# A change to a kernel

A Trainium2 kernel in raw Bass. Each change is traced through the code before it is run; then its result is given, and at the end why.

## The inputs

From the reference program:

~~~python
D_MODEL = 1024
BATCH = 1
SEQ = 1024
DEPTH = 1
CTX_LEN = 256
GRID_W = 64
N_MOD = 6
EPS = 1e-6
GLA_HEADS = 4
GLA_DK = 64
GLA_DV = 128
GLA_LR = 16
GLA_TAU = 16.0
GLA_CHUNK = 64
ML_HEADS = 4
ML_DH = 128
ML_CHUNK = 64
CONV_K = 3
N_GROUPS = 4
EXP_PER_GROUP = 8
N_EXPERTS = N_GROUPS * EXP_PER_GROUP
TOP_K = 2
D_EXPERT = 512
MOE_BLOCK = 128
GLA_QK_W = GLA_HEADS * GLA_DK
GLA_V_W = GLA_HEADS * GLA_DV
ML_W = ML_HEADS * ML_DH
MIX_W = GLA_V_W + ML_W
IN_SPLITS = (GLA_QK_W, GLA_QK_W, GLA_V_W, GLA_V_W, 2 * GLA_LR, 2 * ML_W, ML_W, ML_W, 2 * ML_HEADS, 2 * ML_HEADS)
IN_W = sum(IN_SPLITS)
MIX_WIDTH = 512
N_BRANCH = 4
MLA_HEADS = 8
QK_NOPE = 64
QK_ROPE = 32
V_HEAD = 64
Q_LORA = 384
KV_LORA = 256
ROPE_THETA = 10000.0
Q_BLOCK = 128
POOL_WINDOWS = (2, 4, 8, 16)
POOL_GROUP = MIX_WIDTH // 4
SSD_HEADS = 8
SSD_HEADDIM = 64
SSD_GROUPS = 2
SSD_STATE = 64
SSD_CHUNK = 128
CONV_WIDTH = 4
SSD_XBC = SSD_HEADS * SSD_HEADDIM + 2 * SSD_GROUPS * SSD_STATE
LRU_BLOCKS = 8
def setup_inputs(seed=0):
    out = dict(first_inputs(seed))
    for name, value in second_inputs(seed + 1).items():
        if name != "x":
            out[name + "_2"] = value
    return out
def setup_inputs(seed=0):
    import zlib
    import numpy as np
    out = dict(_drawn_inputs(seed))
    spreads = {}
    factors = {'ml_conv_b': 8.0,
     'ml_i_b': 8.0,
     'ml_norm_g': 3.014,
     'router_group_b': 3.49,
     'router_expert_b': 4.253,
     'q_norm_2': 8.0,
     'kv_norm_2': 8.0,
     'ssd_conv_b_2': 48.168,
     'ssd_d_2': 39.336,
     'lru_conv_b_2': 12.986,
     'lru_b_a_2': 200.0,
     'lru_b_i_2': 64.0,
     'g_ple_2': 200.0,
     'pool_scale_2': 5.961,
     'ssd_dt_bias_2': 64.0,
     'ssd_a_log_2': 8.0,
     'ssd_norm_2': 8.0,
     'lru_w_a_2': 2.925,
     'g_mlp_2': 3.628}
    for name, (base, spread) in spreads.items():
        noise = np.random.default_rng([zlib.crc32(name.encode()), seed]).standard_normal(out[name].shape)
        drawn = base * np.exp(spread * noise) if base else spread * noise
        out[name] = __import__('jax').numpy.asarray(drawn.astype(out[name].dtype))
    for name, factor in factors.items():
        out[name] = (out[name] * factor).astype(out[name].dtype)
    return out
~~~

## The kernel

This version passes the check below. Parts that the changes do not touch are left out, as marked.

~~~python
import math
from contextlib import ExitStack
import numpy as np
import concourse.bass as bass
from concourse import mybir
F32 = mybir.dt.float32
I32 = mybir.dt.int32
F32R = mybir.dt.float32r
U32 = mybir.dt.uint32
ALU = mybir.AluOpType
ACT = mybir.ActivationFunctionType
AX = mybir.AxisListType
P = 128
D = 1024
KD = D // P
SEQ, CTX = 1024, 256
TOT = CTX + SEQ
EPS = 1e-6
CH = 128
NCC, NCX = CTX // CH, SEQ // CH
NCH = NCC + NCX
GRID_W = 64
NEG = -1e30
BANK = 512
NE, NG, EG, DE = 32, 4, 8, 512
# ... lines 26 to 38 left out
    def sb(self, name, shape, dt=F32):
        return self.stack.enter_context(self.nc.sbuf_tensor(f"{self.name}_{name}", shape, dt, align_bytes=ALIGN if dt == F32R else 32))
    def ps(self, name, shape=(P, BANK)):
        return self.stack.enter_context(self.nc.psum_tensor(f"{self.name}_{name}", list(shape), F32))
    def sem(self, name):
        self.used.append(self.nc.alloc_semaphore(f"{self.name}_{name}"))
        return self.used[-1]
    def sems(self, name, n):
        return [self.sem(f"{name}{i}") for i in range(n)]
class Steps:
    def __init__(self, eng, sem, n=0):
        self.eng, self.sem, self.n = eng, sem, n
    def then(self, ins):
        ins.then_inc(self.sem, 1)
        self.n = self.n + 1
        self.eng.wait_ge(self.sem, self.n)
# ... lines 55 to 96 left out
ML_H, ML_D = 4, 128
ORDER = [list(range(NCH)), list(range(NCC - 1, -1, -1)) + list(range(NCH - 1, NCC - 1, -1))]
# ... lines 99 to 102 left out
class Head:
    NT, SLABS, RING = 2 * KD, 4, 3
    PIECES = [(0, BANK), (BANK, BANK), (2 * BANK, CTX)]
    def __init__(self, nc, s, q, A, C, hh, hl, banks):
        self.nc, self.A, self.C, self.h, self.mod = nc, A, C, (hh, hl), C["mod"]
        self.cs, self.bias = s.sb("cs", [P, KD, 2]), s.sb("bias", [P, 6 * KD])
        self.x = q.sb("x", [P, KD, TOT])
        self.w, self.rows = [q.sb(f"w{j}", [P, 4 * BANK]) for j in range(self.RING)], q.sb("rows", [2, self.NT * P])
# ... lines 111 to 113 left out
        self.pm, self.ps, self.slab = banks[0], banks[1:4], banks[4:8]
# ... lines 115 to 118 left out
        self.moved, self.turned = s.sem("h_moved"), s.sem("h_turned")
# ... lines 120 to 134 left out
        S = self.nc.scalar
# ... lines 136 to 157 left out
        mm_ = self.nc.tensor.matmul
# ... lines 159 to 171 left out
            mm = self.nc.tensor.transpose(self.pm[:, 2 * n:2 * n + 2], self.rows[:, n * P:(n + 1) * P], self.C["ident"][0:2, 0:2])
        mm.then_inc(self.turned, 1)
    def vector(self, dve):
        V, st = self.nc.vector, Steps(dve, self.own)
# ... lines 176 to 229 left out
class Inputs:
    def __init__(self, nc, s, A, R, hh, hl, banks):
        self.nc, self.A, self.R, self.h, self.banks = nc, A, R, (hh, hl), banks
# ... lines 233 to 237 left out
        self.filled, self.begun, self.taken, self.rounded, self.turned, self.placed = (
            s.sem("z_" + n) for n in ("filled", "begun", "taken", "rounded", "turned", "placed"))
        self.w_in, self.split, self.used, self.stored = s.sems("w_in", 2), s.sems("split", 2), s.sems("used", 2), s.sems("z_stored", 3)
        self.made = self.moved = 0
        self.first = len(self.pieces) - sum(map(sum, MEMORY_FILLS))
        self.bank = [i % 3 if i < self.first else i % 2 for i in range(len(self.pieces))]
        self.modulated, self.reduced, self.biased = s.sem("z_modulated"), s.sem("z_reduced"), s.sem("z_biased")
        self.quarters = self.sums = 0
        self.rows = [i for i, p in enumerate(self.pieces) if Z_V <= p[0] < Z_MQK or Z_MV <= p[0] < Z_G]
# ... lines 247 to 270 left out
    def multiply(self, pe, count=1):
        for i in range(self.made, min(self.made + count, len(self.pieces))):
            n, a, m, last = self.pieces[i]
            j = n % 2
            pe.wait_ge(self.split[j], n // 2 + 1)
            earlier = [x for x in range(i) if self.bank[x] == self.bank[i]]
            if earlier:
                pe.wait_ge(self.taken, earlier[-1] + 1)
            if n == 0:
                self.head.ready(pe, i)
            out = self.banks[self.bank[i]][:, 0:m]
            for k in range(KD):
                part = slice(k * P, (k + 1) * P)
                mm = product3(self.nc, out, (self.high[j][:, part], self.low[j][:, part]), (self.h[0][:, k, a:a + m], self.h[1][:, k, a:a + m]), k == 0, k == KD - 1)
            mm.then_inc(self.used[j] if last else self.begun, 1)
            self.made += 1
    def rest(self, i):
        return self.A["ada_w"][Head.SLABS + i // 4][:, i % 4 * D:(i % 4 + 1) * D]
    def modulate(self, dve, count):
        for i in range(self.quarters, min(self.quarters + count, N_REST)):
            n, s = N_Z + i, i // 4
            dve.wait_ge(self.w_in[n % 2], 16 * (n // 2 + 1))
            if i % 4 == 0 and s >= 2:
                dve.wait_ge(self.reduced, s - 1)
            for x in range(2):
                k, w, acc = i % 4 * 2 + x, self.raw[n % 2][:, x * BANK:(x + 1) * BANK], self.acc[s % 2][:]
                dve.wait_ge(self.modulated, 2 * i + x)
                if k == 0:
                    self.nc.vector.tensor_scalar(acc, w, self.head.cs[:, k, 0:1], None, ALU.mult).then_inc(self.modulated, 1)
                else:
                    self.nc.vector.scalar_tensor_tensor(acc, w, self.head.cs[:, k, 0:1], acc, ALU.mult, ALU.add).then_inc(self.modulated, 1)
            self.quarters += 1
# ... lines 303 to 309 left out
    def bias(self, dve, out):
# ... lines 311 to 313 left out
    def arrived(self, eng, i):
        n, a, m, last = self.pieces[i]
# ... lines 316 to 319 left out
    def take(self, act, count, to=None):
        S = self.nc.scalar
        for i in range(self.moved, min(self.moved + count, len(self.pieces))):
            n, a, m, last = self.pieces[i]
            src = self.banks[self.bank[i]][:, 0:m]
            self.arrived(act, i)
            if i in self.slot:
                use = [x for x in self.slot if self.slot[x] == self.slot[i] and x < i]
                if use and max(use) in self.rows:
                    act.wait_ge(self.turned, self.rows.index(max(use)) + 1)
                if use and max(use) in self.out:
                    act.wait_ge(self.stored[self.slot[i]], 16 * sum(x in self.out for x in use))
                S.activation(self.ob[self.slot[i]][:, 0:m], src, ACT.Copy).then_inc(self.taken, 1)
            else:
                dst = to(n, a, m)
                for x, (d, lo, hi) in enumerate(dst):
                    ins = S.activation(d, src[:, lo:hi] if len(d.shape) == 2 else src[:, lo:hi].rearrange("p (r c) -> p r c", c=GRID_W), ACT.Copy)
                ins.then_inc(self.taken, 1)
            self.moved += 1
    def store(self, sp, n):
        for i, (tile, a, m, last) in enumerate(self.pieces):
            if tile == n:
                sp.wait_ge(self.taken, i + 1)
                sp.dma_start(self.R["z_g"][self.gate_of(n)][:, a - CTX:a - CTX + m], self.ob[self.slot[i]][:, 0:m]).then_inc(self.stored[self.slot[i]], 16)
    def turn(self, pe, bank, ident):
        x = self.turns
        i = self.rows[x]
        n, a, m, last = self.pieces[i]
# ... lines 348 to 354 left out
    def place(self, act, bank, v):
        x = self.places
        n, a, m, last = self.pieces[self.rows[x]]
        head = n - Z_V if n < Z_MQK else n - Z_MV
        act.wait_ge(self.turned, x + 1)
        self.nc.scalar.activation(v[:, a // P:(a + m) // P, head, 0:P], bank[:, 0:m].rearrange("p (c t) -> p c t", t=P), ACT.Copy).then_inc(self.placed, 1)
        self.places += 1
class Embedding:
    UNITS = 2 * KD
    def __init__(self, nc, s, A, R, Z, hs, mem):
        self.nc, self.A, self.R, self.Z, self.mem, self.raw = nc, A, R, Z, mem, mem.emb_raw
        self.high, self.low = ([hs[:, x, k, 0:D] for k in range(4)] for x in range(2))
        self.arrived, self.rounded, self.split, self.made, self.taken = (s.sem("e_" + n) for n in ("arrived", "rounded", "split", "made", "taken"))
        self.stored = s.sems("e_stored", 3)
        self.multiplied = self.moved = 0
# ... lines 370 to 376 stand in the diff
                pool.wait_ge(self.split, i)
            pool.dma_start(raw if i < 2 else raw.rearrange("p (n c) -> p n c", n=4), part).then_inc(self.arrived, 16)
            if i == 0:
                self.Z.arrived(pool, len(self.Z.pieces) - 1)
            pool.wait_ge(self.arrived, 16 * (i + 1))
# ... lines 382 to 384 left out
    def multiply(self, pe, count):
        for m in range(self.multiplied, min(self.multiplied + count, self.UNITS)):
            n, c = divmod(m, 2)
            if m == 0:
                pe.wait_ge(self.split, 4)
                pe.wait_ge(self.Z.taken, len(self.Z.pieces))
            if m >= 2:
                pe.wait_ge(self.taken, m - 1)
            cut = slice(c * BANK, (c + 1) * BANK)
            for k in range(2):
                w = slice((n % 4 * 2 + k) * P, (n % 4 * 2 + k + 1) * P)
                x = 2 + n // 4
                mm = product3(self.nc, self.Z.banks[m % 2][:], (self.high[x][:, w], self.low[x][:, w]), (self.high[k][:, cut], self.low[k][:, cut]), k == 0, k == 1)
            mm.then_inc(self.made, 1)
            self.multiplied += 1
    def take(self, act, count):
        for m in range(self.moved, min(self.moved + count, self.UNITS)):
            n, c = divmod(m, 2)
            j = m % 3
            if m < 3:
                act.wait_ge(self.Z.stored[j], 16 * sum(self.Z.slot[i] == j for i in self.Z.out))
            else:
                act.wait_ge(self.stored[j], 16 * (m // 3))
            act.wait_ge(self.made, m + 1)
            self.nc.scalar.activation(self.Z.ob[j][:], self.Z.banks[m % 2][:], ACT.Copy).then_inc(self.taken, 1)
            act.wait_ge(self.taken, m + 1)
            act.dma_start(self.R["pw"][n][:, c * BANK:(c + 1) * BANK], self.Z.ob[j][:]).then_inc(self.stored[j], 16)
            self.moved += 1
# ... lines 413 to 415 left out
class GridConv:
    TILES, QUERIES, ROWS = 8, 4, SEQ // GRID_W
    def __init__(self, nc, s, q, A, R, w, b):
        self.nc, self.A, self.R, self.w, self.b = nc, A, R, w, b
# ... lines 420 to 422 left out
        self.consts, self.zeroed, self.summed, self.own, self.gated, self.stored = (
            s.sem("c_" + n) for n in ("consts", "zeroed", "summed", "own", "gated", "stored"))
        self.steps = 0
# ... lines 426 to 441 left out
        V, j, rows = self.nc.vector, n % 2, self.ROWS
        st = Steps(dve, self.own, self.steps)
# ... lines 444 to 458 left out
        self.steps = st.n
    def gate(self, act, n):
        act.wait_ge(self.summed, n + 1)
        cut = slice(0 if n >= self.QUERIES else CTX, TOT)
# ... lines 463 to 465 left out
class Linear:
# ... lines 467 to 471 left out
        self.nc, self.A, self.R, self.Z, self.pa, self.pk, self.pst, self.C = nc, A, R, Z, pa, pk, pst, C
# ... lines 473 to 479 left out
            self.state, self.mid, self.o = t.sb("state", [P, 4, GLA_DV]), t.sb("mid", [P, 4, GLA_DV]), t.sb("o", [P, 2, GLA_H, GLA_DV])
# ... lines 481 to 504 left out
        V, st = self.nc.vector, Steps(dve, self.own)
# ... lines 506 to 545 left out
        S, u = self.nc.scalar, self.u
# ... lines 547 to 551 left out
        S, g, u, f = self.nc.scalar, self.g, self.u, self.f
# ... lines 553 to 569 left out
    def span(self, n, d):
        return slice(ORDER[d][n] * CH, (ORDER[d][n] + 1) * CH)
    def step_tensor(self, pe, n, fills):
        mm_, pa, pk, pst = self.nc.tensor.matmul, self.pa, self.pk, self.pst
# ... lines 574 to 576 left out
        if i >= 0:
            if i:
                pe.wait_ge(self.o_taken, 2 * i)
            for d in range(2):
                for h in range(GLA_H):
                    r, at = slice(64 * (h % 2), 64 * (h % 2) + 64), (2 * d + h // 2) * CH
# ... lines 583 to 586 left out
            mm = self.nc.tensor.transpose(pk[:, q * CH:(q + 1) * CH], self.qk[q // 2][:, 2 + q % 2, self.span(n, q // 2)], self.C["ident"][:])
        mm.then_inc(self.kt_done, 1)
        self.Z.multiply(pe, fills[0])
        if i >= 0:
            pe.wait_ge(self.masked, i * 2 + 2)
            pe.wait_ge(self.mid_done, i + 1)
            for d in range(2):
                for h in range(GLA_H):
                    r, at = slice(64 * (h % 2), 64 * (h % 2) + 64), (2 * d + h // 2) * CH
# ... lines 596 to 605 left out
    def step_vector(self, dve, n, between):
        V = self.nc.vector
        st = Steps(dve, self.own, self.done + 3 * n)
# ... lines 609 to 627 left out
        V.tensor_tensor(self.state[:], self.state[:], self.mid[:], ALU.add).then_inc(self.stated, 1)
        dve.wait_ge(self.stated, n + 2)
    def kt_scalar(self, act, n):
        act.wait_ge(self.kt_done, n + 1)
        act.wait_ge(self.stepped, n)
        self.nc.scalar.activation(self.kt[:], self.pk[:].rearrange("p (q t) -> p q t", t=CH), ACT.Copy).then_inc(self.kt_taken, 1)
    def o_scalar(self, act, n):
# ... lines 635 to 637 left out
        act.wait_ge(self.o_done, i + 1)
        if i:
            act.wait_ge(self.o_stored, 32 * i)
        for x in range(2):
            self.nc.scalar.activation(self.o[:, :, x::2, :], self.pa[:, x].rearrange("p (d h e) -> p d h e", d=2, h=2), ACT.Copy).then_inc(self.o_taken, 1)
        act.wait_ge(self.o_taken, 2 * i + 2)
        for d in range(2):
            at = self.chunk(n, d) - NCC
            act.dma_start(self.R["og"][d, at * CH:(at + 1) * CH, :], self.o[:, d].rearrange("p h e -> p (h e)")).then_inc(self.o_stored, 16)
    def over(self, eng):
        eng.wait_ge(self.o_stored, 32 * NCX)
        eng.wait_ge(self.conv.stored, 16 * self.conv.TILES)
        eng.wait_ge(self.stated, NCH + 1)
class Memory:
    W = ML_D + 1
    def __init__(self, nc, s, q, A, R, Z, banks, C, earlier):
# ... lines 654 to 677 stand in the diff
        sp.wait_ge(self.zeroed, 2)
        for d in range(2):
            r = slice(32 * d, 32 * d + 4)
            sp.dma_start(self.ig[r, :], self.R["z_small"][4 * d:4 * d + 4, :]).then_inc(self.got, 16)
            sp.dma_start(self.fg[r, :], self.R["z_small"][32 + 4 * d:36 + 4 * d, :]).then_inc(self.got, 16)
        sp.dma_start(self.ib[:], self.A["ml_i_b"]).then_inc(self.got, 16)
        sp.dma_start(self.fb[:], self.A["ml_f_b"]).then_inc(self.got, 16)
    def gates_vector(self, dve):
        V, st = self.nc.vector, Steps(dve, self.own)
        ig, fg, t, unit = self.ig, self.fg, self.t, self.unit
        self.earlier.over(dve)
        V.memset(self.v[:, :, :, ML_D:], 1.0).then_inc(self.fourth, 1)
        V.memset(ig[:], 0.0).then_inc(self.zeroed, 1)
        V.memset(fg[:], 0.0).then_inc(self.zeroed, 1)
        st.then(V.memset(unit[:], 1.0))
        dve.wait_ge(self.got, 96)
        st.then(V.tensor_scalar(fg[:], fg[:], self.fb[:], None, ALU.add))
        st.then(V.scalar_tensor_tensor(t[:], fg[:], -1.0, fg[:], ALU.mult, ALU.min))
        dve.wait_ge(self.exped, 2)
        st.then(V.scalar_tensor_tensor(fg[:], fg[:], 0.0, t[:], ALU.min, ALU.subtract))
        seg = [[(slice(0, 4), slice(0, TOT), None)],
               [(slice(32, 36), slice(CTX - 1, None, -1), None), (slice(32, 36), slice(TOT - 1, CTX - 1, -1), 0)]]
        st.then(V.memset(t[:], 0.0))
        for d in range(2):
            for r, c, first in seg[d]:
                st.then(V.tensor_tensor_scan(out=t[r, c], data0=unit[r, c], data1=fg[r, c],
                                             initial=0.0 if first is None else t[r, 0:1], op0=ALU.mult, op1=ALU.add))
        st.then(V.tensor_scalar(ig[:], ig[:], self.ib[:], None, ALU.add))
        st.then(V.tensor_tensor(ig[:], ig[:], t[:], ALU.subtract))
        st.then(V.memset(fg[:], 0.0))
        for d in range(2):
            for r, c, first in seg[d]:
                st.then(V.tensor_tensor_scan(out=fg[r, c], data0=ig[r, c], data1=ig[r, c],
# ... lines 711 to 721 stand in the diff
        S.activation(self.t[:], self.t[:], ACT.Exp).then_inc(self.exped, 1)
# ... lines 723 to 733 stand in the diff
            n = min(8, 2 * NCH - 8 * b)
# ... lines 735 to 740 stand in the diff
    def late(self, n, d):
# ... lines 742 to 765 stand in the diff
            if n in REDUCED:
# ... lines 767 to 779 stand in the diff
                    pe.wait_ge(self.q_in[d], i + 1)
# ... lines 781 to 812 stand in the diff
            act.dma_start(self.R["om"][d, self.late(n, d), :], self.o[:, d].rearrange("p h e -> p (h e)")).then_inc(self.stored[d], 16)
    def vector(self, dve):
        V, H, W = self.nc.vector, ML_H, self.W
        heads = lambda x: x.rearrange("p (h t) -> p h t", h=H)
        three = lambda x: x[:, 0:3 * W].rearrange("p (h t) -> p h t", t=W)
# ... lines 818 to 862 stand in the diff
                dve.wait_ge(self.den_read, 3 * i + 3)
                st.then(V.scalar_tensor_tensor(self.den[:], self.den[:], -1.0, self.den[:], ALU.mult, ALU.max))
                for d in range(2):
                    st.then(V.tensor_tensor(self.den[:, d], self.den[:, d], self.cols[:, NCH + ORDER[d][n], d], ALU.max))
                st.then(V.reciprocal(self.den[:], self.den[:]))
                for d in range(2):
                    if i:
# ... lines 870 to 891 stand in the diff
        pa, pk, pst = s.ps("pa", [P, 2, BANK]), s.ps("pk"), s.ps("pst", [P, 2, BANK])
        blank = s.sb("blank", [P, P])
        Z = Inputs(nc, s, A, R, hs[:, 0], hs[:, 1], [s.ps(f"z{j}") for j in range(3)])
        constants = Linear.constants(s)
        with Stage(nc, "hd") as q:
# ... lines 897 to 899 left out
        with Stage(nc, "ml") as q:
            mem = Memory(nc, s, q, A, R, Z, [pa[:, 0], pa[:, 1], pst[:, 0], pst[:, 1], pk[:], Z.banks[2][:]], C, lin)
        mem.emb = emb = Embedding(nc, s, A, R, Z, hs, mem)
        turned = [pst[:, 0], pst[:, 1]]
        lin_v = lin.v[:].rearrange("p c (h e) -> p c h e", h=GLA_H)
        with nc.Block() as block:
            @block.sync
            def _(sp):
# ... lines 908 to 912 left out
                for n in range(N_Z):
# ... lines 914 to 916 left out
                    if n == 2:
                        sp.wait_ge(C["blanked"], 1)
                        sp.dma_start(R["yrows"][NE * SLOT:NBLK * SLOT, :].rearrange("(p b) (x n) -> p (b x) n", p=P, n=P),
                                     blank[:].unsqueeze(1).broadcast_to([P, KD * (NBLK - NE), P])).then_inc(C["cleared"], 16)
                        sp.dma_start(R["slots"].rearrange("(p b c) n -> p b (c n)", p=P, b=10),
                                     blank[:, 0:80].bitcast(I32).unsqueeze(1).broadcast_to([P, 10, 80])).then_inc(C["cleared"], 16)
# ... lines 923 to 1026 left out
class Bridge:
    H, NO, NW, NB, NT, NU = 8, 3, 3, 2, 3, 2 * KD
    def __init__(self, nc, A, R, C):
        self.nc, self.A, self.R, self.C, self.mod = nc, A, R, C, C["mod"]
# ... lines 1031 to 1039 left out
        self.rows_in = [m.sb(f"rows_in{j}", [P, D]) for j in range(2)]
# ... lines 1041 to 1045 left out
        self.hot, self.both, self.cum = s.sb("hot", [P, NCX, 2, NE]), s.sb("both", [P, NCX, NE]), s.sb("cum", [P, NCX, NE])
# ... lines 1047 to 1081 left out
        A, R = self.A, self.R
# ... lines 1083 to 1183 left out
        T, C, mod = self.nc.tensor, self.C, self.mod
# ... lines 1185 to 1295 left out
        S = self.nc.scalar
# ... lines 1297 to 1423 left out
        V, mod, H = self.nc.vector, self.mod, self.H
        st = Steps(dve, self.own)
        heads = lambda x: x.rearrange("p (h e) -> p h e", h=H)
# ... lines 1427 to 1675 left out
        px, py, pg, pu, pt = s.ps("px", [P, 2 * BANK]), s.ps("py", [P, 2 * BANK]), s.ps("pg"), s.ps("pu"), s.ps("pt")
        carry = s.sb("carry", [P, 1])
        idx_in, scattered, stored = s.sem("idx_in"), s.sem("scattered"), s.sems("stored", 2)
        (carried, rounded, left, used, turned, xh_done, xl_done, silu, hid_done, h_turned, hh_done, hl_done, taken) = (s.sem(n) for n in (
            "carried", "rounded", "left", "used", "turned", "xh_done", "xl_done", "silu", "hid_done", "h_turned", "hh_done", "hl_done", "taken"))
# ... lines 1681 to 1732 left out
                        mm = nc.tensor.transpose(px[:, k * P:(k + 1) * P], x[j][:, k * P:(k + 1) * P], C["ident"][:])
# ... lines 1734 to 1744 left out
                        mm = nc.tensor.transpose(pt[:, k * P:(k + 1) * P], hid[:, k * P:(k + 1) * P], C["ident"][:])
# ... lines 1746 to 1888 left out
SH, SHD, SDN = 8, 64, 64
# ... lines 1890 to 1896 left out
        self.nc, self.A, self.R, self.C, self.h, self.gains = nc, A, R, C, (high, rest), gains
# ... lines 1898 to 1906 left out
        self.got, self.x_in = s.sems("j_got", self.NR), s.sems("j_x_in", 4)
# ... lines 1908 to 1917 left out
        cut = slice(q * 2 * P, (q + 1) * 2 * P)
# ... lines 1919 to 1924 left out
    def store(self, sp):
        for k in range(KD):
            sp.wait_ge(self.ended, k + 1)
            sp.dma_start(self.R["xa"][k], self.x[:, k, :]).then_inc(self.stored, 16)
        self.over(sp)
# ... lines 1930 to 1954 left out
        V, st = self.nc.vector, Steps(dve, self.own)
        at = lambda t: slice(t * P, (t + 1) * P)
# ... lines 1957 to 2026 left out
        S = self.nc.scalar
# ... lines 2028 to 2062 left out
        T, C = self.nc.tensor, self.C
# ... lines 2064 to 2110 left out
        self.nc, self.R, self.h, self.total, self.banks = nc, R, h, 2 * N_UG, banks
        self.W = Weights(nc, s, A["w_ug"], D, N_UG)
        self.ob = [s.sb(f"ob{j}", [P, SEQ]) for j in range(2)]
        self.begun, self.taken, self.stored = s.sem("begun"), s.sem("u_taken"), s.sems("u_stored", 2)
# ... lines 2115 to 2123 left out
        W, g, j = self.W, self.nc.gpsimd, n % 2
# ... lines 2125 to 2148 left out
    def multiply(self, pe, count=1):
        for m in range(self.made, min(self.made + count, self.total)):
            if m >= self.AHEAD:
                self.unit(pe, m)
            self.made += 1
# ... lines 2154 to 2159 left out
    def take(self, act, count=1):
        for m in range(self.moved, min(self.moved + count, self.total)):
            n, c = divmod(m, 2)
            if c:
                act.wait_ge(self.W.used[n % 2], n // 2 + 1)
            else:
                act.wait_ge(self.begun, n + 1)
                if n >= 2:
                    act.wait_ge(self.stored[n % 2], n // 2 * 16)
            self.nc.scalar.activation(self.ob[n % 2][:, c * BANK:(c + 1) * BANK], self.banks[m % len(self.banks)][:], ACT.Copy).then_inc(self.taken, 1)
            self.moved += 1
    def store(self, sp, n):
        sp.wait_ge(self.taken, 2 * n + 2)
        dst = self.R["u"][n] if n < N_U else self.R["gates"][n - N_U]
        sp.dma_start(dst, self.ob[n % 2][:]).then_inc(self.stored[n % 2], 16)
# ... lines 2175 to 2180 left out
        self.got, self.angled, self.own, self.done = s.sem("r_got"), s.sem("r_angled"), s.sem("r_own"), s.sem("r_done")
# ... lines 2182 to 2188 left out
        V, st, cosf, sinf = self.nc.vector, Steps(dve, self.own), self.cos, self.sin
# ... lines 2190 to 2213 left out
        self.nc, self.A, self.R, self.F, self.ps = nc, A, R, F, banks
# ... lines 2215 to 2220 left out
        (self.got, self.convd, self.summed, self.gated, self.ready, self.own, self.stored, self.done, self.act_own, self.gelued) = (
            s.sem("l_" + n) for n in ("got", "convd", "summed", "gated", "ready", "own", "stored", "done", "act_own", "gelued"))
# ... lines 2223 to 2308 left out
    def store(self, act, n):
        act.wait_ge(self.done, n + 1)
        act.dma_start(self.R["y"][12 + n], self.g[n][:]).then_inc(self.stored, 16)
# ... lines 2312 to 2601 left out
class Attention:
    QB = SEQ // P
    SCALE = (NOPE + ROPE) ** -0.5
# ... lines 2605 to 2771 left out
        def take(parts):
            nonlocal begun
            begun += parts
            F.take(act, made + begun // 2 - F.moved)
# ... lines 2776 to 3041 left out
class Tail:
    NB, NW, NHID, NPW = 6, 3, KD + 1, 8
# ... lines 3044 to 3163 left out
    def scalar(self, act):
# ... lines 3165 to 3173 left out
        for u, (kind, c, q, n) in enumerate(self.units):
            b, cut = self.banks[self.place[u] % self.NB], slice(c * BANK, (c + 1) * BANK)
# ... lines 3176 to 3206 left out
    def vector(self, dve):
# ... lines 3208 to 3222 left out
        def scale(j, k):
            at = self.x[:, k, j % 2 * BANK:(j % 2 + 1) * BANK]
# ... lines 3225 to 3236 left out
        def remainder(j, k):
            cut = slice(j % 2 * BANK, (j % 2 + 1) * BANK)
            dve.wait_ge(self.h_high, j * KD + k + 1)
            V.tensor_tensor(self.h[1][:, k, cut], self.y[k % 2][:], self.h[0][:, k, cut].bitcast(F32), ALU.subtract).then_inc(self.h_low, 1)
        for u, (kind, c, q, n) in enumerate(self.units):
            b, at, i = self.banks[self.place[u] % self.NB], self.x[:, n, c * BANK:(c + 1) * BANK], self.rank[u]
# ... lines 3243 to 3254 left out
            if kind == self.EMB:
# ... lines 3256 to 3260 left out
                V.tensor_tensor(at, at, self.sg[i % 2][:], ALU.add).then_inc(self.added, 1)
# ... lines 3262 to 3276 left out
def tail(nc, A, R, C, out, high, rest, gains):
    with Stage(nc, "t") as s:
        T = Tail(nc, s, A, R, C, out, high, rest, gains)
        with nc.Block() as block:
# ... lines 3281 to 3287 left out
            def _(pe):
                T.tensor(pe)
            @block.scalar
            def _(act):
                T.scalar(act)
# ... lines 3293 to 3299 stand in the diff
    R = {k: nc.dram_tensor(k, shape, F32, kind="Internal").ap() for k, shape in SCRATCH.items()}
    R["slots"] = nc.dram_tensor("slots", ((NBLK + 2) * SLOT, 16), I32, kind="Internal").ap()
    with Stage(nc, "all") as s:
        C = {k: s.sb(k, shape, dt) for k, shape, dt in (
            ("keep", [P, 2, P], I32), ("cut", [P, 2, P], F32), ("cutq", [P, P], F32), ("ident", [P, P], F32),
            ("earlier", [P, P], F32))}
        load(nc, "consts", [(t[:], A[k]) for k, t in C.items()])
        C["ones"], C["mod"], C["dest"], C["wt"] = s.sb("ones", [P, P]), s.sb("mod", [P, 6 * KD, 2]), s.sb("dest", [P, NCX, 2], I32), s.sb("wt", [P, NCX, 2])
        filled = s.sem("filled")
# ... lines 3309 to 3323 left out
def lay_out(I):
# ... lines 3325 to 3332 left out
    q, k, v, g, lr, mqk, mv, mo, mi, mf = np.split(w, np.cumsum([256, 256, 512, 512, 32, 1024, 512, 512, 8]), axis=1)
# ... lines 3334 to 3366 left out
def lay_out_second(I, A):
# ... lines 3368 to 3370 left out
    last = np.zeros((D, P), w.dtype)
# ... lines 3372 to 3425 left out
~~~

## The check

Each version is built for the chip and then run in the instruction-level simulator with its race detector on. The run must end, and the outputs must be finite and agree with the reference within bounds. A version can fail by a data race, a semaphore race, a deadlock, NaN or inf, wrong values, a read of memory that it has not written, or a refusal by the build. The simulator fills memory that was never written with NaN and refuses most reads of bytes that still belong to an earlier tile.

## Change 1, to the kernel above

~~~diff
--- before.py
+++ after.py
@@ -370,7 +370,7 @@
     def gpsimd(self, pool):
         A, g = self.A, self.nc.gpsimd
         parts = [A["pT"][:, 0, :], A["pT"][:, 1, :], *(A["w_ple"][4 * x:4 * x + 4, :, D:D + 2 * P].rearrange("n p c -> p n c") for x in range(2))]
-        pool.wait_ge(self.mem.start, 2)
+        pool.wait_ge(self.mem.start, 1)
         for i, part in enumerate(parts):
             raw = self.raw[:]
             if i:
@@ -654,24 +654,26 @@
         self.nc, self.A, self.R, self.Z, self.C, self.earlier = nc, A, R, Z, C, earlier
         self.X, self.Q, self.EQ, self.EX = banks[0:4:2], banks[1:4:2], banks[4], banks[5]
         self.banks = [banks[0], banks[1], banks[4]]
-        self.negm, self.cols = q.sb("negm", [64, TOT]), q.sb("cols", [P, 2 * NCH, 2, ML_H])
+        self.cols, self.mend, self.mbefore = q.sb("cols", [P, 2 * NCH, 2, ML_H]), q.sb("mend", [P, NCH, 2, ML_H]), q.sb("mbefore", [P, NCH, 2, ML_H])
+        self.kd = q.sb("kd", [P, 2, NCH, 2, ML_H])
         self.ib, self.fb = q.sb("ib", [64, 1]), q.sb("fb", [64, 1])
         self.v = q.sb("v", [P, NCH, ML_H, self.W])
         with Stage(nc, q.name + "a") as t:
-            self.ig, self.fg, self.t, self.unit = (t.sb(n, [64, TOT]) for n in ("ig", "fg", "t", "unit"))
+            self.ig, self.fg, self.t, self.unit, self.negm = (t.sb(n, [64, TOT]) for n in ("ig", "fg", "t", "unit", "negm"))
         with Stage(nc, q.name + "b") as t:
             self.q, self.k = t.sb("q", [P, ML_H, SEQ]), t.sb("k", [P, ML_H, TOT])
-            self.arg, self.inter, self.kw = ([t.sb(f"{n}{d}", [P, ML_H, CH]) for d in range(2)] for n in ("arg", "inter", "kw"))
+            self.arg, self.kw = ([t.sb(f"{n}{d}", [P, ML_H, CH]) for d in range(2)] for n in ("arg", "kw"))
+            self.inter = [[t.sb(f"inter{d}{x}", [P, ML_H, CH]) for x in range(2)] for d in range(2)]
             self.state, self.o = t.sb("state", [P, 2, ML_H, self.W]), t.sb("o", [P, 2, ML_H, CH])
-            self.den, self.kd = t.sb("den", [P, 2, ML_H]), t.sb("kd", [P, 2, 2, ML_H])
+            self.den = t.sb("den", [P, 2, ML_H])
             Z.acc = [t.sb(f"acc{j}", [P, BANK]) for j in range(2)]
             self.emb_raw = t.sb("emb_raw", [P, D])
-            self.mbefore = t.sb("mbefore", [P, 2, ML_H])
-        (self.zeroed, self.got, self.exped, self.rows, self.turned, self.own, self.read, self.in_, self.start, self.o_done, self.den_read, self.stepped, self.updated) = (
-            s.sem("m_" + n) for n in ("zeroed", "got", "exped", "rows", "turned", "own", "read", "in", "start", "o_done", "den_read", "stepped", "updated"))
-        self.decayed, self.fourth, self.given = s.sem("m_decayed"), s.sem("m_fourth"), s.sem("m_given")
-        self.rows_up, self.args, self.exps, self.qk_done, self.kt_done, self.q_in, self.weighed, self.kw_done, self.gave, self.arg_own, self.stored = (
-            s.sems("m_" + n, 2) for n in ("rows_up", "args", "exps", "qk_done", "kt_done", "q_in", "weighed", "kw_done", "gave", "arg_own", "stored"))
+        (self.zeroed, self.got, self.exped, self.rows, self.turned, self.own, self.read, self.k_in, self.queries_in, self.start, self.o_done, self.den_read, self.stepped, self.updated) = (
+            s.sem("m_" + n) for n in ("zeroed", "got", "exped", "rows", "turned", "own", "read", "k_in", "queries_in", "start", "o_done", "den_read", "stepped", "updated"))
+        self.decayed, self.fourth, self.given, self.sent, self.rates = (s.sem("m_" + n) for n in ("decayed", "fourth", "given", "sent", "rates"))
+        self.masked, self.inter_exped, self.arg_exped, self.qk_done, self.kt_done, self.q_in, self.weighed, self.kw_done, self.stored = (
+            s.sems("m_" + n, 2) for n in ("masked", "inter_exped", "arg_exped", "qk_done", "kt_done", "q_in", "weighed", "kw_done", "stored"))
+        self.rows_in = [s.sems(f"m_rows_in{d}", 2) for d in range(2)]
     def gates_load(self, sp):
         self.earlier.over(sp)
         sp.wait_ge(self.earlier.spilled, 16)
@@ -711,11 +713,21 @@
                                              initial=0.0 if first is None else fg[r, 0:1], op0=ALU.max, op1=ALU.max))
         st.then(V.tensor_scalar(self.negm[:], fg[:], -1.0, None, ALU.mult))
         V.tensor_tensor(t[:], self.negm[:], t[:], ALU.subtract).then_inc(self.rows, 1)
-        self.steps = st.n
         for b in range(3):
             dve.wait_ge(self.turned, b + 1)
             n = min(8, 2 * NCH - 8 * b)
             V.tensor_copy(self.cols[:, 8 * b:8 * b + n], self.banks[b][:, 0:n * 64].rearrange("p (c d r) -> p c d r", d=2, r=32)[:, :, :, 0:ML_H]).then_inc(self.read, 1)
+        mend, before, kd = self.mend, self.mbefore, self.kd
+        V.tensor_copy(mend[:], self.EQ[:, 256:256 + 2 * ML_H * NCH].rearrange("p (d h c) -> p c d h", d=2, h=ML_H)).then_inc(self.read, 1)
+        dve.wait_ge(self.read, 4)
+        st.then(V.memset(before[:], 0.0))
+        st.then(V.tensor_scalar(before[:, 1:, 0], mend[:, 0:NCH - 1, 0], -1.0, None, ALU.mult))
+        st.then(V.tensor_scalar(before[:, 0:NCC - 1, 1], mend[:, 1:NCC, 1], -1.0, None, ALU.mult))
+        st.then(V.tensor_scalar(before[:, NCC:NCH - 1, 1], mend[:, NCC + 1:, 1], -1.0, None, ALU.mult))
+        st.then(V.tensor_scalar(before[:, NCH - 1, 1], mend[:, 0, 1], -1.0, None, ALU.mult))
+        st.then(V.tensor_tensor(kd[:, 0], self.cols[:, 0:NCH], mend[:], ALU.add))
+        V.tensor_tensor(kd[:, 1], before[:], mend[:], ALU.add).then_inc(self.rates, 1)
+        self.steps = st.n
     def gates_scalar(self, act):
         S = self.nc.scalar
         act.wait_ge(self.own, 3)
@@ -723,11 +735,24 @@
         act.wait_ge(self.exped, 1)
         S.activation(self.t[:], self.t[:], ACT.Ln, bias=1.0).then_inc(self.exped, 1)
     def loads(self, act):
+        S = self.nc.scalar
+        act.wait_ge(self.rows, 1)
+        for d in range(2):
+            act.dma_start(self.R["negm"][d, 0], self.negm[32 * d:32 * d + ML_H, :]).then_inc(self.sent, 16)
         act.wait_ge(self.read, 3)
-        S = self.nc.scalar
         S.activation(self.cols[:, NCH:], self.cols[:, NCH:], ACT.Exp).then_inc(self.exped, 1)
-        act.dma_start(self.q[:], self.R["mqk"][0:4, :, CTX:TOT].rearrange("n p t -> p n t")).then_inc(self.in_, 16)
-        act.dma_start(self.k[:], self.R["mqk"][4:8].rearrange("n p t -> p n t")).then_inc(self.in_, 16)
+        act.wait_ge(self.rates, 1)
+        S.activation(self.kd[:], self.kd[:], ACT.Exp).then_inc(self.exped, 1)
+        act.wait_ge(self.exped, 4)
+        S.activation(self.kd[:, 0], self.kd[:, 0], ACT.Copy, scale=ML_D ** -0.5).then_inc(self.exped, 1)
+        act.wait_ge(self.sent, 32)
+        act.dma_start(self.k[:], self.R["mqk"][4:8].rearrange("n p t -> p n t")).then_inc(self.k_in, 16)
+        act.dma_start(self.q[:], self.R["mqk"][0:4, :, CTX:TOT].rearrange("n p t -> p n t")).then_inc(self.queries_in, 16)
+        for i in range(2):
+            self.load_rows(act, i)
+    def load_rows(self, act, i):
+        for d in range(2):
+            act.dma_start(self.inter[d][i % 2][:], self.R["negm"][d][:, :, self.span(NCC + i, d)].broadcast_to([P, ML_H, CH])).then_inc(self.rows_in[d][i % 2], 16)
     def gates_tensor(self, pe):
         pe.wait_ge(self.rows, 1)
         for b in range(3):
@@ -735,6 +760,12 @@
             for j in range(n):
                 a, c = (8 * b + j) // NCH, (8 * b + j) % NCH
                 mm = self.nc.tensor.transpose(self.banks[b][:, j * 64:(j + 1) * 64], (self.ig, self.t)[a][:, c * CH:(c + 1) * CH], self.C["ident"][0:64, 0:64])
+            if b == 2:
+                for d in range(2):
+                    for h in range(ML_H):
+                        at = 256 + (d * ML_H + h) * NCH
+                        mm = self.nc.tensor.matmul(self.EQ[:, at:at + NCH], self.C["ident"][0:64, 32 * d + h:32 * d + h + 1].broadcast_to([64, P]),
+                                                   self.negm[:, (CH - 1 if d == 0 else 0)::CH], start=True, stop=True)
             mm.then_inc(self.turned, 1)
     def span(self, n, d):
         return slice(ORDER[d][n] * CH, (ORDER[d][n] + 1) * CH)
@@ -742,24 +773,29 @@
         return slice((ORDER[d][n] - NCC) * CH, (ORDER[d][n] - NCC + 1) * CH)
     def four(self, bank, four, d):
         return [bank[:, h * self.W:(h + 1) * self.W] for h in range(3)] + [four[:, d * self.W:(d + 1) * self.W]]
+    def keys_tensor(self, pe, n):
+        for d in range(2):
+            if n:
+                pe.wait_ge(self.updated, 3 * (n - 1) + d + 1)
+            for h in range(ML_H):
+                mm = self.nc.tensor.transpose(self.X[d][:, h * CH:(h + 1) * CH], self.k[:, h, self.span(n, d)], self.C["ident"][:])
+            mm.then_inc(self.kt_done[d], 1)
     def tensor(self, pe, fills):
         mm_, Z, H = self.nc.tensor.matmul, self.Z, ML_H
-        pe.wait_ge(self.in_, 32)
-        pe.wait_ge(self.read, 3)
-        pe.wait_ge(self.start, 2)
+        pe.wait_ge(self.k_in, 16)
+        pe.wait_ge(self.read, 4)
+        pe.wait_ge(self.start, 1)
         pe.wait_ge(self.fourth, 1)
         pe.wait_ge(Z.taken, Z.first)
+        self.keys_tensor(pe, 0)
         for n in range(NCH):
             i = n - NCC
-            for d in range(2):
-                if n:
-                    pe.wait_ge(self.updated, 3 * (n - 1) + d + 1)
-                for h in range(H):
-                    mm = mm_(self.X[d][:, h * CH:(h + 1) * CH], self.C["ident"][0:64, 32 * d + h:32 * d + h + 1].broadcast_to([64, P]), self.negm[:, self.span(n, d)], start=True, stop=True)
-                mm.then_inc(self.rows_up[d], 1)
-                if i >= 0:
-                    if i:
-                        pe.wait_ge(self.given, 3 * i)
+            if i >= 0:
+                if i == 0:
+                    pe.wait_ge(self.queries_in, 16)
+                else:
+                    pe.wait_ge(self.given, 3 * i)
+                for d in range(2):
                     for h in range(H):
                         mm = mm_(self.Q[d][:, h * CH:(h + 1) * CH], self.k[:, h, self.span(n, d)], self.q[:, h, self.late(n, d)], start=True, stop=True)
                     mm.then_inc(self.qk_done[d], 1)
@@ -767,13 +803,6 @@
                 Z.reduce(pe, self.EQ, REDUCED[n])
             Z.multiply(pe, fills[n][0])
             self.emb.multiply(pe, EMBED_FILLS[n][0])
-            for d in range(2):
-                pe.wait_ge(self.args[d], n + 1)
-                for h in range(H):
-                    mm = self.nc.tensor.transpose(self.X[d][:, h * CH:(h + 1) * CH], self.k[:, h, self.span(n, d)], self.C["ident"][:])
-                mm.then_inc(self.kt_done[d], 1)
-            Z.multiply(pe, fills[n][1])
-            self.emb.multiply(pe, EMBED_FILLS[n][1])
             pe.wait_ge(self.updated, 3 * n)
             if i >= 0:
                 for d in range(2):
@@ -781,32 +810,54 @@
                     pe.wait_ge(self.weighed[d], i + 1)
                     for h, out in enumerate(self.four(self.Q[d], self.EQ, d)):
                         mm_(out, self.arg[d][:, h, :], self.v[:, ORDER[d][n], h, :], start=True, stop=False)
-                        mm = mm_(out, self.inter[d][:, h, :], self.state[:, d, h, :], start=False, stop=True)
+                        mm = mm_(out, self.inter[d][i % 2][:, h, :], self.state[:, d, h, :], start=False, stop=True)
                     mm.then_inc(self.o_done, 1)
             for d in range(2):
                 pe.wait_ge(self.kw_done[d], n + 1)
                 for h, out in enumerate(self.four(self.X[d], self.EX, d)):
                     mm = mm_(out, self.kw[d][:, h, :], self.v[:, ORDER[d][n], h, :], start=True, stop=True)
                 mm.then_inc(self.stepped, 1)
-            Z.multiply(pe, fills[n][2])
-            self.emb.multiply(pe, EMBED_FILLS[n][2])
+            Z.multiply(pe, fills[n][1])
+            self.emb.multiply(pe, EMBED_FILLS[n][1])
+            if n + 1 < NCH:
+                self.keys_tensor(pe, n + 1)
+    def keys_scalar(self, act, n):
+        for d in range(2):
+            act.wait_ge(self.kt_done[d], n + 1)
+            if n:
+                act.wait_ge(self.stepped, 2 * (n - 1) + d + 1)
+            for h in range(ML_H):
+                ins = self.nc.scalar.activation(self.kw[d][:, h, :], self.X[d][:, h * CH:(h + 1) * CH], ACT.Copy, scale=self.kd[:, 0, ORDER[d][n], d, h:h + 1])
+            ins.then_inc(self.kw_done[d], 1)
+    def decays_scalar(self, act, n):
+        S, i = self.nc.scalar, n - NCC
+        for d in range(2):
+            c, inter = ORDER[d][n], self.inter[d][i % 2]
+            act.wait_ge(self.masked[d], i + 1)
+            for h in range(ML_H):
+                ins = S.activation(inter[:, h, :], inter[:, h, :], ACT.Exp, bias=self.mbefore[:, c, d, h:h + 1])
+            ins.then_inc(self.inter_exped[d], 1)
+            for h in range(ML_H):
+                ins = S.activation(self.arg[d][:, h, :], self.arg[d][:, h, :], ACT.Exp, bias=self.cols[:, c, d, h:h + 1])
+            ins.then_inc(self.arg_exped[d], 1)
     def scalar(self, act, fills):
-        S, Z = self.nc.scalar, self.Z
+        Z = self.Z
+        self.keys_scalar(act, 0)
         for n in range(NCH):
             i = n - NCC
-            for d in range(2):
-                act.wait_ge(self.args[d], n + 1)
-                if i >= 0:
-                    S.activation(self.inter[d][:], self.inter[d][:], ACT.Exp).then_inc(self.exps[d], 1)
-                    S.activation(self.arg[d][:], self.arg[d][:], ACT.Exp).then_inc(self.exps[d], 1)
-                S.activation(self.kd[:, d], self.kd[:, d], ACT.Exp).then_inc(self.exps[d], 1)
-            Z.take(act, fills[n][0] + fills[n][1])
-            self.emb.take(act, EMBED_FILLS[n][0] + EMBED_FILLS[n][1])
-            if i > 0:
-                self.store(act, n - 1)
-            Z.take(act, fills[n][2])
-            self.emb.take(act, EMBED_FILLS[n][2])
-        self.store(act, NCH - 1)
+            Z.take(act, fills[n][0])
+            self.emb.take(act, EMBED_FILLS[n][0])
+            if NCC <= n + 1 < NCH:
+                self.decays_scalar(act, n + 1)
+            if i >= 0:
+                self.store(act, n)
+            if 0 <= i < NCX - 2:
+                act.wait_ge(self.o_done, 2 * i + 2)
+                self.load_rows(act, i + 2)
+            Z.take(act, fills[n][1])
+            self.emb.take(act, EMBED_FILLS[n][1])
+            if n + 1 < NCH:
+                self.keys_scalar(act, n + 1)
     def store(self, act, n):
         for d in range(2):
             act.wait_ge(self.given, 3 * (n - NCC + 1))
@@ -818,45 +869,34 @@
         both = lambda x: x[:, 0:2 * W].rearrange("p (d t) -> p d t", t=W)
         wide = lambda x, w=CH: x.unsqueeze(2).broadcast_to([P, x.shape[1], w])
         scale = ML_D ** -0.5
-        dve.wait_ge(self.exped, 3)
-        for x in (self.state, self.mbefore):
-            V.memset(x[:], 0.0).then_inc(self.start, 1)
-        dve.wait_ge(self.start, 2)
+        dve.wait_ge(self.sent, 32)
+        V.memset(self.state[:], 0.0).then_inc(self.start, 1)
+        dve.wait_ge(self.start, 1)
         st = Steps(dve, self.own, self.steps)
-        dve.wait_ge(self.in_, 32)
+        dve.wait_ge(self.exped, 5)
+        def mask(n):
+            i = n - NCC
+            for d in range(2):
+                dve.wait_ge(self.rows_in[d][i % 2], 16 * (i // 2 + 1))
+                V.tensor_tensor(self.arg[d][:], self.inter[d][i % 2][:], self.C["cut"][:, d].unsqueeze(1).broadcast_to([P, H, CH]), ALU.add).then_inc(self.masked[d], 1)
+        def weigh_queries(n):
+            i = n - NCC
+            if i == 0:
+                dve.wait_ge(self.queries_in, 16)
+            for d in range(2):
+                dve.wait_ge(self.inter_exped[d], i + 1)
+                inter = self.inter[d][i % 2]
+                V.tensor_tensor(inter[:], inter[:], self.q[:, :, self.late(n, d)], ALU.mult).then_inc(self.q_in[d], 1)
         for n in range(NCH):
             i = n - NCC
-            for d in range(2):
-                last = CH - 1 if d == 0 else 0
-                bcol = self.cols[:, ORDER[d][n], d]
-                dve.wait_ge(self.rows_up[d], n + 1)
-                pm = heads(self.X[d][:])
-                mend = pm[:, :, last]
-                st.then(V.tensor_tensor(self.kd[:, d, 0], bcol, mend, ALU.add))
-                st.then(V.tensor_tensor(self.kd[:, d, 1], self.mbefore[:, d], mend, ALU.add))
-                if i >= 0:
-                    st.then(V.tensor_tensor(self.inter[d][:], pm, wide(self.mbefore[:, d]), ALU.add))
-                    st.then(V.tensor_tensor(self.arg[d][:], pm, wide(bcol), ALU.add))
-                    st.then(V.tensor_tensor(self.arg[d][:], self.arg[d][:], self.C["cut"][:, d].unsqueeze(1).broadcast_to([P, H, CH]), ALU.min))
-                V.tensor_scalar(self.mbefore[:, d], mend, -1.0, None, ALU.mult).then_inc(self.args[d], 1)
-            self.Z.modulate(dve, MODULATION_FILLS[n][0])
-            for d in range(2):
-                e = n if i < 0 else i * 3 + NCC
-                if i >= 0:
-                    dve.wait_ge(self.exps[d], e + 1)
-                    V.tensor_tensor(self.inter[d][:], self.inter[d][:], self.q[:, :, self.late(n, d)], ALU.mult).then_inc(self.q_in[d], 1)
-                    dve.wait_ge(self.exps[d], e + 2)
+            if i >= 0:
+                for d in range(2):
+                    dve.wait_ge(self.arg_exped[d], i + 1)
                     dve.wait_ge(self.qk_done[d], i + 1)
                     V.scalar_tensor_tensor(self.arg[d][:], heads(self.Q[d][:]), scale, self.arg[d][:], ALU.mult, ALU.mult).then_inc(self.weighed[d], 1)
-                dve.wait_ge(self.exps[d], e + (1 if i < 0 else 3))
-                dve.wait_ge(self.kt_done[d], n + 1)
-                V.scalar_tensor_tensor(self.kw[d][:], heads(self.X[d][:]), scale, wide(self.kd[:, d, 0]), ALU.mult, ALU.mult).then_inc(self.kw_done[d], 1)
-            self.Z.modulate(dve, MODULATION_FILLS[n][1])
+            self.Z.modulate(dve, MODULATION_FILLS[n][0])
             if i >= 0:
                 dve.wait_ge(self.o_done, 2 * i + 2)
-            for d in range(2):
-                V.tensor_tensor(self.state[:, d], self.state[:, d], wide(self.kd[:, d, 1], W), ALU.mult).then_inc(self.decayed, 1)
-            if i >= 0:
                 for d in range(2):
                     V.tensor_copy(self.den[:, d, 0:3], three(self.Q[d])[:, :, ML_D]).then_inc(self.den_read, 1)
                 V.tensor_copy(self.den[:, :, 3], both(self.EQ)[:, :, ML_D]).then_inc(self.den_read, 1)
@@ -870,22 +910,28 @@
                         dve.wait_ge(self.stored[d], 16 * i)
                     V.tensor_tensor(self.o[:, d, 0:3], three(self.Q[d])[:, :, 0:ML_D], wide(self.den[:, d, 0:3]), ALU.mult).then_inc(self.given, 1)
                 V.tensor_tensor(self.o[:, :, 3], both(self.EQ)[:, :, 0:ML_D], wide(self.den[:, :, 3]), ALU.mult).then_inc(self.given, 1)
-            self.Z.modulate(dve, MODULATION_FILLS[n][2])
+            if NCC <= n + 1 < NCH:
+                mask(n + 1)
+            self.Z.modulate(dve, MODULATION_FILLS[n][1])
+            for d in range(2):
+                V.tensor_tensor(self.state[:, d], self.state[:, d], wide(self.kd[:, 1, ORDER[d][n], d], W), ALU.mult).then_inc(self.decayed, 1)
             dve.wait_ge(self.decayed, 2 * n + 2)
             for d in range(2):
                 dve.wait_ge(self.stepped, 2 * n + d + 1)
                 V.tensor_tensor(self.state[:, d, 0:3], self.state[:, d, 0:3], three(self.X[d]), ALU.add).then_inc(self.updated, 1)
             V.tensor_tensor(self.state[:, :, 3], self.state[:, :, 3], both(self.EX), ALU.add).then_inc(self.updated, 1)
             dve.wait_ge(self.updated, 3 * n + 3)
-            self.Z.modulate(dve, MODULATION_FILLS[n][3])
+            if NCC <= n + 1 < NCH:
+                weigh_queries(n + 1)
+            self.Z.modulate(dve, MODULATION_FILLS[n][2])
     def over(self, eng):
         for d in range(2):
             eng.wait_ge(self.stored[d], 16 * NCX)
 LINEAR_FILLS = [(1, 1)] * 4 + [(2, 1)] * 4 + [(1, 1)] * 2
-MEMORY_FILLS = [(1, 0, 1)] * 6 + [(0, 0, 0)] * 4
-REDUCED = {6: 1, 7: 2, 8: 2, 9: 1}
-EMBED_FILLS = [(0, 0, 0)] * 7 + [(2, 2, 2)] * 2 + [(2, 2, 0)]
-MODULATION_FILLS = [(0, 0, 0, 0)] * 5 + [(1, 2, 1, 2)] * 2 + [(2, 2, 2, 2)] + [(1, 2, 1, 2)] * 2
+MEMORY_FILLS = [(1, 1)] * 6 + [(0, 0)] * 4
+REDUCED = {6: 1, 7: 2, 8: 1, 9: 2}
+EMBED_FILLS = [(0, 0)] * 7 + [(3, 3)] * 2 + [(2, 2)]
+MODULATION_FILLS = [(0, 0, 0)] * 4 + [(0, 0, 1), (1, 2, 2)] + [(2, 2, 2)] * 3 + [(2, 3, 3)]
 def first_scans(nc, A, R, mod, C):
     with Stage(nc, "zs") as s:
         hs = s.sb("hs", [P, 2, KD, TOT], F32R)
@@ -3293,7 +3339,7 @@
             @block.vector
             def _(dve):
                 T.vector(dve)
-SCRATCH = dict(z_small=(64, TOT), z_g=(KD, P, SEQ), mqk=(8, P, TOT), og=(2, SEQ, 512), om=(2, SEQ, 512),
+SCRATCH = dict(z_small=(64, TOT), z_g=(KD, P, SEQ), mqk=(8, P, TOT), og=(2, SEQ, 512), om=(2, SEQ, 512), negm=(2, 1, ML_H, TOT),
                x1=(KD, P, SEQ), h2rows=(SEQ, D), yrows=(NBLK * SLOT, D),
                u=(N_U, P, SEQ), gates=(4 * KD, P, SEQ), y=(16, P, SEQ), xa=(KD, P, SEQ), xb=(KD, P, SEQ), pw=(KD, P, SEQ))
 def program(nc, A, out):
~~~

### Trace

Step 1. Hunks in order.
- `Embedding.gpsimd`: the wait on `mem.start` drops from 2 to 1, before DMAs into `emb_raw`.
- `Memory.__init__`: `negm` moves into stage "a". `mend`, `mbefore` and `kd` become whole tables in `q`; `inter` gets two buffers per direction. Semaphores are renamed; `sent`, `rates` and `rows_in` are new.
- `gates_vector`: copies `mend` from `EQ[:, 256:336]`, then builds `mbefore` and `kd`, ending in `rates`.
- `loads`: `negm` goes to DRAM, `kd` is exponentiated and scaled, `k` and `q` are loaded, and rows are broadcast into `inter`.
- `gates_tensor`: eight small matmuls into EQ.
- `tensor`, `scalar`, `vector`: transposes one chunk ahead, `kw` made on ScalarE, masking by add, fills in two or three places.
- Constants, and `SCRATCH["negm"]`.

Step 2. Do stages "a" and "b" collide, now that `negm` lies in "a"? ACT waits `rates` and `sent` 32 before its DMAs into `k`, `q` and `inter`. `rates` follows DVE's `turned` 3 wait, so PE has finished with `ig`, `t` and `negm`. DVE waits `sent` 32 before `V.memset(self.state[:], 0.0)`. Pool's `start` 1 follows that memset, and only one memset remains to count. Closed by those waits.

Step 3. EQ columns. Block b=2 has n=4, so transposes fill 0..255; the matmuls fill 256 + 8·10 = up to 335, inside 512. `negm[:, 127::128]` and `negm[:, 0::128]` each give 10 columns. Rows 4..31 of `negm` come from zeroed `fg`, so the selector meets finite values. `turned` 3 is on the last matmul, and PE waits `read` 4 before later use of EQ.

Step 4. Are the tables right? For d=0, chunk c takes -mend[c-1], and chunk 0 takes 0. ORDER[1] is 1,0,9,8,…,2: chunk 1 takes 0, chunk 0 takes chunk 1, chunk 9 takes chunk 0, chunks 2..8 take c+1. The four assignments write exactly that, and `kd` is the old sum for each chunk.

Step 5. Rows. `R["negm"][d]` is [1,4,1280]; the slice broadcasts to [128,4,128]. The DRAM write is waited by `sent` 32 before the read. i=0 and i=1 are loaded up front; i=2 reuses buffer 0 after `o_done` 2, and its wait is 32 on `rows_in[d][0]`. The last, i=7, is issued at i=5 after `o_done` 12. One DMA is in flight per `rows_in` semaphore.

Step 6. Mask: `min` becomes `add` of `cut`. Zero for kept places and a huge negative for cut ones gives the same exponentials after the bias. The line filling `cut` is left out; the old `min` against exponents at most 0 fits zero but does not prove it. This remains a smaller risk of wrong values.

Step 7. `arg` and `inter` ownership. mask(n+1) overwrites `arg[d]` after DVE's `o_done` 2i+2. ACT exponentiates after `masked`, DVE multiplies after `inter_exped`, PE reads after `q_in` and `weighed`. At n=1, mask(2) has no earlier PE reader. At n=9 nothing is masked. Each handover has its wait.

Step 8. Can the pipeline lock? At step n, ACT takes fills[0] and then waits `masked` for n+1; DVE posts that after `o_done` of n. PE reaches it using `arg_exped` of n, given one step earlier. `kw_done` n was also given one step earlier, and keys_tensor(n+1) waits `updated` 3n+d+1. No cycle appears.

Step 9. Fills. MEMORY 12 as before, EMBED 6+6+4 = 16. Modulation ends steps 4..9 at 1, 6, 12, 18, 24, 32 quarters. Reductions by step 6..9 total 1, 3, 4, 6 slabs and need 4, 12, 16, 24 quarters; 6, 12, 18, 24 stand ready. Slab 2 needs `reduced` 1 in step 6, slab 3 needs 2 in step 7, slab 5 needs 4 in step 8, slab 7 needs 6 in step 9: all met before they block PE. `reduce` itself is left out.

Step 10. Space: `q` loses 5120 and gains 1280 bytes; "b" gains 4096 and loses about 96. Growth is about 160 bytes.

Step 11. Who orders the scaled `kd` before its first use as a pointer scale? The writer on ACT is `S.activation(self.kd[:, 0], self.kd[:, 0], ACT.Copy, scale=ML_D ** -0.5).then_inc(self.exped, 1)`, making `exped` 5. The reader on ACT is in `keys_scalar(act, 0)`: `scale=self.kd[:, 0, ORDER[d][n], d, h:h + 1]`. Its printed wait is only `kt_done[d]` ≥ 1.

Could `kt_done` carry the order? PE signals it after `k_in` 16, `read` 4, `start` 1, `fourth` 1 and `Z.taken` ≥ `Z.first`. `read` and `fourth` come from DVE work before `rates`. `start` comes from DVE after `sent` 32; DVE's `exped` 5 wait stands after `start`, so `start` does not carry it. `k_in` comes from a DMA that ACT issues after the copy, with only `sent` 32 waited, and `sent` belongs to earlier DMAs. Issuing a DMA shows that the copy was dispatched, not finished.

Step 12. Does ScalarE's own queue close this? The Trainium skill's VectorE page reports that, with no semaphore between, a [P,1] result used as the next op's scalar operand is read stale, and names the same for a ScalarE accumulator output used as `scale`. FIFO order is therefore not enough. The same function waits `exped` 4 between the Exp and the Copy on `kd`, but nothing waits for 5 on ACT. At n=0 no printed ACT instruction stands between writer and reader.

Could `Z.taken` hide an edge? `Z.first` counts the pieces before the memory fills, and lines 923 to 1026, which order the ACT block, are left out. An intervening ACT instruction whose completion PE awaits would close it; none is printed. Later trips are safe: by n=1 `stepped` passes through earlier `kw` completions on ACT.

Step 13. Weighing. Aliasing, tables, fills and rows hold. The fault met first is the read of `kd[:, 0]` by the first `keys_scalar` activation, against the preceding Copy on the same engine with `exped` 5 unawaited. A race detector should report this whatever the timing. The unseen `cut` values rank behind it. The forecast is a data race, with doubt left by the unseen ACT block.

Verdict before the run: it fails with a data race (chance of passing: 40 in 100).

### Result

The version passed the check. It also gave the right result on a Trainium2 chip.

## Why change 1 passed

A near version failed with a data race:

~~~text
PsumBankConflict: PSUM bank conflict (core 0): DVE READ(zs_pk) and the earlier PE WRITE(zs_pk) both use PSUM bank 2, partitions 0-31, and nothing orders them: the earlier instruction is PE instruction #1819 and engine DVE is only synchronized with PE instructions through #1811.
Prior Instruction I-2552 :  PE Matmult out=[dt.float32@zs_pk_set+326:[[512, 128], [1, 10]]] in=[dt.float32@mla_negm_set:[[1280, 64], [128, 10]], dt.float32@all_ident_set+35:[[128, 64], [0, 128]]] start_tensor_calc=True stop_tensor_calc=True tile_size=(64, 128) tile_position=(0, 0)  update:S[zs_m_turned]++1
[cut]
~~~

From that version to this one:

~~~diff
--- before.py
+++ after.py
@@ -719,5 +719,4 @@
             V.tensor_copy(self.cols[:, 8 * b:8 * b + n], self.banks[b][:, 0:n * 64].rearrange("p (c d r) -> p c d r", d=2, r=32)[:, :, :, 0:ML_H]).then_inc(self.read, 1)
         mend, before, kd = self.mend, self.mbefore, self.kd
-        dve.wait_ge(self.turned, 4)
         V.tensor_copy(mend[:], self.EQ[:, 256:256 + 2 * ML_H * NCH].rearrange("p (d h c) -> p c d h", d=2, h=ML_H)).then_inc(self.read, 1)
         dve.wait_ge(self.read, 4)
@@ -762,11 +761,11 @@
                 a, c = (8 * b + j) // NCH, (8 * b + j) % NCH
                 mm = self.nc.tensor.transpose(self.banks[b][:, j * 64:(j + 1) * 64], (self.ig, self.t)[a][:, c * CH:(c + 1) * CH], self.C["ident"][0:64, 0:64])
+            if b == 2:
+                for d in range(2):
+                    for h in range(ML_H):
+                        at = 256 + (d * ML_H + h) * NCH
+                        mm = self.nc.tensor.matmul(self.EQ[:, at:at + NCH], self.C["ident"][0:64, 32 * d + h:32 * d + h + 1].broadcast_to([64, P]),
+                                                   self.negm[:, (CH - 1 if d == 0 else 0)::CH], start=True, stop=True)
             mm.then_inc(self.turned, 1)
-        for d in range(2):
-            for h in range(ML_H):
-                at = 256 + (d * ML_H + h) * NCH
-                mm = self.nc.tensor.matmul(self.EQ[:, at:at + NCH], self.C["ident"][0:64, 32 * d + h:32 * d + h + 1].broadcast_to([64, P]),
-                                           self.negm[:, (CH - 1 if d == 0 else 0)::CH], start=True, stop=True)
-        mm.then_inc(self.turned, 1)
     def span(self, n, d):
         return slice(ORDER[d][n] * CH, (ORDER[d][n] + 1) * CH)
@@ -931,7 +930,7 @@
 LINEAR_FILLS = [(1, 1)] * 4 + [(2, 1)] * 4 + [(1, 1)] * 2
 MEMORY_FILLS = [(1, 1)] * 6 + [(0, 0)] * 4
-REDUCED = {6: 1, 7: 1, 8: 1, 9: 2}
+REDUCED = {6: 1, 7: 2, 8: 1, 9: 2}
 EMBED_FILLS = [(0, 0)] * 7 + [(3, 3)] * 2 + [(2, 2)]
-MODULATION_FILLS = [(0, 0, 0)] * 4 + [(0, 0, 1)] + [(1, 1, 2)] + [(2, 1, 2)] * 4
+MODULATION_FILLS = [(0, 0, 0)] * 4 + [(0, 0, 1), (1, 2, 2)] + [(2, 2, 2)] * 3 + [(2, 3, 3)]
 def first_scans(nc, A, R, mod, C):
     with Stage(nc, "zs") as s:
~~~

The easiest place to break was EQ. `self.banks = [banks[0], banks[1], banks[4]]` makes the third transpose bank EQ itself (`pk`), which also receives the eight `mend` matmuls.

In the near version those matmuls followed the `b` loop and carried a fourth `turned`. DVE's `cols` copy for b=2 waited only `dve.wait_ge(self.turned, b + 1)`, that is 3, given by the last transpose. PE could therefore write columns 256 to 335 while DVE read 0 to 255. The message fits: DVE is synchronized through #1811, the last transpose, and the eight matmuls are #1812 to #1819; its offset 326 is 256 + 70, the last of them. The `mend` copy had waited for 4, and b=0 and b=1 read other banks, so the reader is the b=2 copy, the only DVE read between the waits for 3 and 4.

Here `if b == 2:` puts the matmuls before `mm.then_inc(self.turned, 1)`, so `turned` 3 covers every EQ write, and the wait for 4 goes.

The rule is in the message and on the Trainium skill's PSUM page: two engines collide on one bank and quadrant even at disjoint columns. No chip run of the near version is shown.

The trace in hindsight. Step 13 went wrong: it turned step 12's "nothing waits for 5 on ACT", which holds in the printed code, into a race that the detector "should report", though step 12 itself said that the ACT block is not printed. Step 12's "no printed ACT instruction stands between writer and reader" is also false as worded: `loads` prints a wait and six DMA issues after the Copy, though no compute instruction. The page's stale cases are a `tensor_reduce` result and a ScalarE accumulator output used as the next op's operand, and a `tensor_copy` of the tail of a tile that the previous op just wrote. Here the reader also needs `kt_done`, which follows `pe.wait_ge(self.k_in, 16)`, a load of `k` that ACT issues after the Copy. That spacing makes a stale read unlikely in time, but it is not a stated completion order. What the detector accepted as ordering is not shown, and its pass does not settle the chip rule; the one chip run was right.

Step 3 did close the real risk with "`turned` 3 is on the last matmul", but did not name the b=2 copy as EQ's concurrent reader. Step 9 skipped slabs 4 and 6; they need `reduced` 3 in step 7 and 5 in step 9, and both are met.

To carry over. When new matmuls go into a PSUM bank that another engine already reads, check that the semaphore value this earlier reader waits for is given after the last new write, or that the new writes wait for this reader, even where the columns are disjoint.
